# A change to a kernel

A Trainium2 kernel in raw Bass. Each change is traced through the code before it is run; then its result is given, and at the end why.

## The inputs

From the reference program:

~~~python
D_MODEL = 1024
BATCH = 1
SEQ = 1024
DEPTH = 1
SB_HEADS = 16
SB_HEAD_DIM = 64
SB_WIDTH = SB_HEADS * SB_HEAD_DIM
SB_BLOCK = 128
GLA_HEADS = 4
GLA_KEY_WIDTH = D_MODEL // 2
GLA_VALUE_WIDTH = D_MODEL
GLA_DK = GLA_KEY_WIDTH // GLA_HEADS
GLA_DV = GLA_VALUE_WIDTH // GLA_HEADS
GLA_GATE_RANK = 16
GLA_GATE_TAU = 16.0
GLA_CHUNK = 64
D_FF = -(-8 * D_MODEL // (3 * 256)) * 256
RMS_EPS = 1e-6
IN_SIZES = (SB_WIDTH, SB_WIDTH, SB_WIDTH,
            GLA_KEY_WIDTH, GLA_KEY_WIDTH, GLA_VALUE_WIDTH, GLA_VALUE_WIDTH, GLA_GATE_RANK,
            D_MODEL, D_MODEL)
IN_WIDTH = sum(IN_SIZES)
kernel_name = "hybrid_stickbreak_gla_gated_block"
_drawn_inputs = setup_inputs
def setup_inputs(seed: int = 0) -> dict:
    key = jax.random.key(seed)
    ks = jax.random.split(key, 16)
    f32 = jnp.float32
    nrm = lambda k, shape, fan_in: jax.random.normal(k, shape, f32) * (fan_in ** -0.5)
    gain = lambda k, shape: 1.0 + 0.02 * jax.random.normal(k, shape, f32)
    return {
        "x": jax.random.normal(ks[0], (BATCH, SEQ, D_MODEL), f32),
        "norm1_g": gain(ks[1], (DEPTH, D_MODEL)),
        "w_in": nrm(ks[2], (DEPTH, D_MODEL, IN_WIDTH), D_MODEL),
        "sb_q_norm_g": gain(ks[3], (DEPTH, SB_HEAD_DIM)),
        "sb_k_norm_g": gain(ks[4], (DEPTH, SB_HEAD_DIM)),
        "gla_gate_w2": nrm(ks[5], (DEPTH, GLA_GATE_RANK, GLA_KEY_WIDTH), GLA_GATE_RANK),
        "gla_gate_b": 0.1 * jax.random.normal(ks[6], (DEPTH, GLA_KEY_WIDTH), f32),
        "gla_out_norm_g": gain(ks[7], (DEPTH, GLA_DV)),
        "w_branch_sb": nrm(ks[8], (DEPTH, SB_WIDTH, D_MODEL), SB_WIDTH),
        "w_branch_gla": nrm(ks[9], (DEPTH, GLA_VALUE_WIDTH, D_MODEL), GLA_VALUE_WIDTH),
        "w_out": nrm(ks[10], (DEPTH, D_MODEL, D_MODEL), D_MODEL),
        "norm2_g": gain(ks[11], (DEPTH, D_MODEL)),
        "w_ffn_gate": nrm(ks[12], (DEPTH, D_MODEL, D_FF), D_MODEL),
        "w_ffn_up": nrm(ks[13], (DEPTH, D_MODEL, D_FF), D_MODEL),
        "w_ffn_down": nrm(ks[14], (DEPTH, D_FF, D_MODEL), D_FF),
    }
def setup_inputs(seed=0):
    import zlib
    import numpy as np
    out = dict(_drawn_inputs(seed))
    spreads = {}
    factors = {'norm1_g': 3.243,
     'sb_q_norm_g': 22.578,
     'sb_k_norm_g': 29.11,
     'gla_gate_b': 3.792,
     'gla_out_norm_g': 8.0,
     'norm2_g': 11.349}
    for name, (base, spread) in spreads.items():
        noise = np.random.default_rng([zlib.crc32(name.encode()), seed]).standard_normal(out[name].shape)
        drawn = base * np.exp(spread * noise) if base else spread * noise
        out[name] = __import__('jax').numpy.asarray(drawn.astype(out[name].dtype))
    for name, factor in factors.items():
        out[name] = (out[name] * factor).astype(out[name].dtype)
    return out
~~~

## The kernel

This version passes the check below. Parts that the changes do not touch are left out, as marked.

~~~python
from contextlib import ExitStack
import numpy as np
import concourse.bass as bass
from concourse import mybir
F32 = mybir.dt.float32
F32R = mybir.dt.float32r
I32 = mybir.dt.int32
BF16 = mybir.dt.bfloat16
ALU = mybir.AluOpType
ACT = mybir.ActivationFunctionType
AX_X = mybir.AxisListType.X
ds = bass.ds
P = 128
S = 1024
D = 1024
KT = D // P
TT = S // P
HALF = 512
NH = S // HALF
EPS = 1e-6
SB_HEADS, SB_DH = 16, 64
# ... lines 22 to 26 left out
TAU = 16.0
# ... lines 28 to 31 left out
def need(eng, sem, value):
    if isinstance(value, int) and value <= 0:
        return
    eng.wait_ge(sem, value)
class Chain:
    def __init__(self, eng, sem):
        self.eng, self.sem, self.base, self.n = eng, sem, 0, 0
# ... lines 39 to 48 left out
class Weights:
    def __init__(self, nc, ctx, name, ring):
        self.nc, self.ring, self.base = nc, ring, 0
        sb = lambda n, dt: ctx.enter_context(nc.sbuf_tensor(f"{name}_{n}", [P, ring, D], dt))
        sem = lambda n: ctx.enter_context(nc.semaphore(f"{name}_{n}"))
        self.ones = ctx.enter_context(nc.sbuf_tensor(f"{name}_ones", [P, 64], F32))
# ... lines 55 to 58 left out
    def prime_pool(self, pool):
        self.nc.gpsimd.memset(self.ones[:], 1.0).then_inc(self.rounded, 1)
        pool.wait_ge(self.rounded, 1)
        pool.sem_inc(self.ready, self.ring)
# ... lines 63 to 72 left out
    def split(self, pool, lot, step, done=None):
# ... lines 74 to 79 left out
        self.nc.gpsimd.tensor_scalar(hi[:, 64:D], raw[:, 64:D], 1.0, 0.0, ALU.mult, ALU.add).then_inc(self.rounded, 1)
        pool.wait_ge(self.rounded, self.base + lot + step + 2)
        for at in (slice(0, D // 2), slice(D // 2, D)):
# ... lines 83 to 90 left out
def project_part(nc, acc, wt, xt, half, part, parts):
    (w_hi, w_lo), (x_hi, x_lo) = wt, xt
    steps = [(a, b, k) for a, b in ((w_hi, x_hi), (w_hi, x_lo), (w_lo, x_hi)) for k in range(KT)]
    per = len(steps) // parts
    ins = None
    for n in range(part * per, (part + 1) * per):
        a, b, k = steps[n]
        ins = nc.tensor.matmul(acc, a[:, k, :], b[:, k, half * HALF:(half + 1) * HALF],
                               start=(n == 0), stop=(n == len(steps) - 1))
    return ins
def constants(nc, ctx):
    sb = lambda n, shape, dt: ctx.enter_context(nc.sbuf_tensor(n, shape, dt))
    c = {
        "ident": sb("ident", [P, P], F32), "ident_b": sb("ident_b", [P, P], BF16),
# ... lines 105 to 128 left out
    for _ in range(3):
        rsqrt_newton(nc, chain, ms, y, u)
def norm_transposed(nc, c, name, src, x, g_all, ssq, gain, hT, W, following):
# ... lines 132 to 135 left out
    with ExitStack() as ctx:
        sb = lambda n, shape, dt=F32: ctx.enter_context(nc.sbuf_tensor(f"{name}_{n}", shape, dt))
        sem = lambda n: ctx.enter_context(nc.semaphore(f"{name}_{n}"))
# ... lines 139 to 141 left out
        bank = [ctx.enter_context(nc.psum_tensor(f"{name}_t{i}", [P, 4, P], F32)) for i in range(BANKS)]
# ... lines 143 to 147 left out
        t_done = sem("t_done")
# ... lines 149 to 153 left out
        with nc.Block() as block:
            @block.sync
            def _(sp):
# ... lines 157 to 163 left out
            def _(act):
# ... lines 165 to 170 left out
                def high(i):
                    for half in range(2):
                        act.wait_ge(t_done, 2 * i + half + 1)
                        nc.scalar.copy(block_of(h_hi, i, half), bank[(2 * i + half) % BANKS][:]).then_inc(hi_done, 1)
# ... lines 175 to 184 left out
            def _(pool):
# ... lines 186 to 190 left out
            def _(dve):
                chain = Chain(dve, dve_step)
                dve.sem_inc(lo_done, BANKS)
# ... lines 194 to 199 left out
                def scale(i):
# ... lines 201 to 204 left out
                def low(i):
                    for half in range(2):
                        dve.wait_ge(hi_done, 2 * i + half + 1)
                        nc.vector.tensor_tensor(block_of(h_lo, i, half), bank[(2 * i + half) % BANKS][:],
                                                block_of(h_hi, i, half), ALU.subtract).then_inc(lo_done, 1)
# ... lines 210 to 218 left out
            def _(pe):
                pe.wait_ge(const_made, CONSTANTS)
                for i in range(TT):
                    pe.wait_ge(xg_ready, i + 1)
                    for half in range(2):
# ... lines 224 to 227 left out
                            ins = nc.tensor.transpose(bank[u][:, q, :], xg[:, i, k * P:(k + 1) * P], c["ident"][:])
                        ins.then_inc(t_done, 1)
SLOTS = 32
SCORE_SLOT = [0, 1, 2, 3, 4, 5, 6, 7, 9, 11, 12, 13, 14, 15, 16, 17]
SCORE_STEPS = [(hh, tb) for hh in range(2) for tb in range(TT)]
WEIGHT_STEPS = [(hh, g, j) for hh in range(2) for g in range(NH) for j in range(4 * g + 4)]
WEIGHT_SLOT = list(range(6, 10)) + list(range(11, 31))
NSC, NWT = len(SCORE_STEPS), len(WEIGHT_STEPS)
# ... lines 236 to 247 left out
BRANCH_SLOT = 22
BRANCH_TILES = 6
BRANCH_RING = 3
# ... lines 251 to 257 stand in the diff
        ps = lambda n, shape: ctx.enter_context(nc.psum_tensor(f"sb_{n}", shape, F32))
        sem = lambda n: ctx.enter_context(nc.semaphore(f"sb_{n}"))
        qs = [sb(f"qs{e}", [P, S], F32R) for e in range(2)]
        kh = [sb(f"kh{e}", [P, S], F32R) for e in range(2)]
        kl = [sb(f"kl{e}", [P, S], F32R) for e in range(2)]
        k_new = sb("k_new", [P, S], F32)
        q_st = sb("q_st", [P, 2, S], F32R)
        k_st = sb("k_st", [P, 2, S], F32R)
        sq = sb("sq", [P, NH, HALF], F32)
        gains = sb("gains", [P, 2], F32)
        ms = sb("ms", [P, 2, TT * 2], F32)
# ... lines 269 to 279 stand in the diff
        o_low = sb("o_low", [SB_DH, HALF], F32)
        og = sb("og", [P, BRANCH_RING, S], F32)
        G = [ps(f"g{h}", [P, HALF]) for h in range(NH)]
        Z = [z0, ps("z1", [P, S])]
        T = ps("t", [P, HALF])
        O = ps("o", [P, HALF])
        g_loaded, gains_made = sem("g_loaded"), sem("gains_made")
        g_done = [sem(f"g_done{h}") for h in range(NH)]
        g_free = [sem(f"g_free{h}") for h in range(NH)]
        sq_ready = sem("sq_ready")
        k_rs_ready = sem("k_rs_ready")
        q_scale_ready = sem("q_scale_ready")
        q_high, k_high = sem("q_high"), sem("k_high")
        split_done = sem("split_done")
# ... lines 294 to 302 stand in the diff
        vt_done = sem("vt_done")
        v_high = sem("v_high")
        v_ready = sem("v_ready")
        av_done = sem("av_done")
        o_free = sem("o_free")
# ... lines 308 to 312 left out
        g_uses = lambda it: 7 + 7 * it
        t_uses = lambda it: NWT * it
        def rows_used(it, e, tb):
            before = WEIGHT_STEPS.index((0, tb // 4, tb)) + 1
            return t_uses(it) + before + (NWT if e == 1 else NWT // 2)
# ... lines 318 to 325 left out
        with nc.Block() as block:
            @block.sync
            def _(sp):
# ... lines 329 to 346 left out
                def send_gate(half, use, row):
                    sp.wait_ge(g_free[half], use + 2)
# ... lines 349 to 352 left out
                def send_o(it):
                    sp.wait_ge(o_free, 4 * it + 5)
                    sp.dma_start(osb_t[ds(it * P, P), :], ot[:]).then_inc(ot_out, 16)
# ... lines 356 to 382 left out
                sp.wait_ge(z_done, NSC * PAIRS)
# ... lines 384 to 391 left out
            @block.gpsimd
            def _(pool):
                W.split(pool, 0, 1)
# ... lines 395 to 409 stand in the diff
                    else:
                        splits = {0: (5, 0), 10: (6, 1), 19: (7, 3), 25: (8, 6)}
                    for s in range(SLOTS):
# ... lines 413 to 420 stand in the diff
                pe.sem_inc(av_done, 2)
                pe.sem_inc(t_done, NWT)
                def fill(it_units, step, eighth, use):
# ... lines 424 to 426 left out
                    if part == 0:
                        pe.wait_ge(g_free[half], use + 1)
# ... lines 429 to 431 left out
                def mean_squares(prep, x, half, use):
                    pe.wait_ge(sq_ready, 4 * prep + 2 * x + half + 1)
                    pe.wait_ge(g_free[half], use + 1)
# ... lines 435 to 438 left out
                def spread_k_rs(prep, half, use):
                    pe.wait_ge(k_rs_ready, prep + 1)
                    pe.wait_ge(g_free[half], use + 1)
                    for t in range(TT // 2):
                        ins = nc.tensor.transpose(G[half][:, t * P:(t + 1) * P], k_rs[:, half * (TT // 2) + t, :],
                                                  c["ident"][:])
                    ins.then_inc(g_done[half], 1)
# ... lines 446 to 452 stand in the diff
                        fill(0, step, eighth, (0, 2, 5)[step])
                    if step < 2:
                        for half in range(NH):
# ... lines 456 to 461 left out
                for eighth in range(8):
                    fill(0, 3, eighth, 6)
                def scores(it, n):
# ... lines 465 to 471 stand in the diff
                    q = qs[e][:, tb * P:(tb + 1) * P]
                    for a in range(0, width, HALF):
                        b = min(a + HALF, (width + 255) // 256 * 256)
                        nc.tensor.matmul(z[:, a:b], q, kh[e][:, a:b], start=True, stop=False)
                        nc.tensor.matmul(z[:, a:b], q, kl[e][:, a:b], start=False, stop=(b < width))
                    nc.tensor.matmul(z[:, width - P:width], c["ident_b"][:], c["not_before"][:],
                                     start=False, stop=True).then_inc(z_done, 1)
                def transposes(it, m, last):
                    e, g, j = WEIGHT_STEPS[m]
# ... lines 481 to 487 stand in the diff
                    for tb in range(first, 4 * g + 4):
                        ins = nc.tensor.transpose(bank[:, (tb - 4 * g) * P:(tb - 4 * g + 1) * P],
                                                  rows[g][:, tb - 4 * g, j * P:(j + 1) * P], c["ident"][:])
                    ins.then_inc(t_done, 1)
                def weigh(it, m):
                    e, g, j = WEIGHT_STEPS[m]
                    a = max(j - 4 * g, 0) * P
                    if j == 0:
                        pe.wait_ge(o_free, 4 * it + 2 * e + g + 1)
                    pe.wait_ge(lo_ready, t_uses(it) + m + 2)
# ... lines 498 to 504 left out
                        both()
                        nc.tensor.matmul(o, v[:, j, e, 0], lo, start=False, stop=False).then_inc(av_done, 1)
# ... lines 507 to 513 stand in the diff
                        at = slice(half * HALF, (half + 1) * HALF)
                        for n, (wp, xp) in enumerate(((0, 0), (0, 1), (1, 0))):
                            nc.tensor.matmul(Z[0][:, at], w[wp][:, k, :], hT[xp][:, k, at],
                                             start=(k == 0 and n == 0), stop=False)
                def body(it, last):
                    for s in range(SLOTS):
# ... lines 520 to 526 stand in the diff
                        if not last and s in MS_SLOT and s not in MS_AFTER:
                            squares(MS_SLOT.index(s))
                        if not last and s in SPREAD_SLOT and s not in SPREAD_AFTER:
                            spread(SPREAD_SLOT.index(s))
                        at = LAST_FILL.index(s) if last and s in LAST_FILL else s
# ... lines 532 to 538 stand in the diff
                        if not last and s in SPREAD_AFTER:
                            spread(SPREAD_SLOT.index(s))
                        if done is not None:
                            weigh(it, done)
                        if last and 0 <= s - BRANCH_SLOT < BRANCH_TILES:
# ... lines 544 to 556 stand in the diff
                    nc.scalar.activation(sq[:, half, :], G[half][:], ACT.Square, scale=SB_DH ** -0.5).then_inc(sq_ready, 1)
                def high_q(prep, half):
                    need(act, stacked, 16 * STACKS * prep)
                    nc.scalar.copy(q_st[:, 0, half * HALF:(half + 1) * HALF], G[half][:]).then_inc(q_high, 1)
                def high_k(prep, half, use):
                    act.wait_ge(g_free[half], use + 2)
# ... lines 563 to 571 stand in the diff
                        act.wait_ge(av_done, used)
                    nc.scalar.copy(v[:, 4 * part:4 * part + 4, :, 0, :], v_block(part)).then_inc(v_high, 1)
                def gate(n_done, half, use):
                    act.wait_ge(g_done[half], use + 1)
                    act.wait_ge(gs_out, 16 * (NH * n_done + 1))
                    nc.scalar.activation(sq[:, half, :], G[half][:], ACT.Sigmoid).then_inc(g_free[half], 1)
                for half in range(NH):
                    square(half, 0)
                for half in range(NH):
                    square(half, 2)
                    high_q(0, half)
# ... lines 583 to 589 stand in the diff
                    gate(0, half, 6)
                def sigmoids(it, n):
                    e, tb = SCORE_STEPS[n]
# ... lines 593 to 604 stand in the diff
                    act.wait_ge(t_done, t_uses(it) + m + 1 + NWT)
                    act.wait_ge(av_done, NWT * it + m + 1)
                    nc.scalar.copy(wt_hi[:, m % 2, a:HALF], weight_bank(m, last)[:, a:HALF]).then_inc(hi_ready, 1)
                def copy_o(it, e, g):
                    m = WEIGHT_STEPS.index((e, g, 4 * g + 3))
                    act.wait_ge(av_done, 2 + NWT * it + m + 1)
                    nc.scalar.copy(o_low[:], O[SB_DH:P, :]).then_inc(half_copied, 1)
                def branch_high(i):
                    act.wait_ge(og_in[i % BRANCH_RING], 16 * (i // BRANCH_RING + 1))
                    nc.scalar.copy(hT[0][:, i, :], og[:, i % BRANCH_RING, :]).then_inc(og_high, 1)
                def body(it, last):
                    for s in range(SLOTS):
# ... lines 617 to 621 left out
                        if not last:
                            if s in (4, 8):
                                if s == 4:
                                    act.wait_ge(gs_out, 16 * (NH * (it + 1) + 1))
                                square(s // 4 - 1, g_uses(it))
                            if s in (12, 16):
                                square(s // 4 - 3, g_uses(it) + 2)
                                high_q(it + 1, s // 4 - 3)
# ... lines 630 to 636 stand in the diff
                                gate(it + 1, 0, g_uses(it) + 6)
                        elif s - 1 in LAST_FILL[3::4]:
                            i = LAST_FILL[3::4].index(s - 1)
                            gate(PAIRS + i // 2, i % 2, g_uses(it) + i // 2)
# ... lines 641 to 644 left out
                    if not last:
                        high_v(it + 1, 1, NWT * (it + 1) + 2)
                        gate(it + 1, 1, g_uses(it) + 6)
                rounds(act, PAIRS, body)
# ... lines 649 to 658 stand in the diff
                def copy_k(prep, half, use):
                    dve.wait_ge(sq_ready, 4 * prep + half + 1)
                    nc.vector.tensor_copy(k_new[:, half * HALF:(half + 1) * HALF], G[half][:]
                                          ).then_inc(g_free[half], 1)
                def low_q(prep, half):
                    dve.wait_ge(q_high, NH * prep + half + 1)
                    at = slice(half * HALF, (half + 1) * HALF)
                    nc.vector.tensor_tensor(q_st[:, 1, at], G[half][:], q_st[:, 0, at], ALU.subtract
                                            ).then_inc(g_free[half], 1)
                def copy_ms(x, half, use):
                    dve.wait_ge(g_done[half], use + 1)
                    nc.vector.tensor_reduce(ms[:, x, TT * half:TT * (half + 1)],
                                            G[half][:].rearrange("p (h d) -> p h d", d=SB_DH), AX_X, ALU.add
                                            ).then_inc(g_free[half], 1)
                def k_root(prep, use, part):
                    if part == 0:
                        chain.enter(SB_CHAIN * prep)
                        for half in range(NH):
                            dve.wait_ge(g_free[half], use + 2)
                        chain.link(nc.vector.tensor_scalar(ms[:, 0, :], ms[:, 0, :], EPS, None, ALU.add))
                        rsqrt_guess(nc, chain, ms[:, 0, :], rms[:, 0, :])
                    rsqrt_newton(nc, chain, ms[:, 0, :], rms[:, 0, :], tmp[:])
                def repeat_k_rs():
                    nc.vector.tensor_copy(k_rs[:].rearrange("p t (e d) -> p (t e) d", e=2),
                                          rms[:, 0, :, None].to_broadcast([P, TT * 2, SB_DH])).then_inc(k_rs_ready, 1)
                def q_root(use):
                    for half in range(NH):
# ... lines 686 to 695 stand in the diff
                    at = slice(half * HALF, (half + 1) * HALF)
                    nc.vector.scalar_tensor_tensor(k_new[:, at], k_new[:, at], gains[:, 0:1], G[half][:],
                                                   ALU.mult, ALU.mult).then_inc(g_free[half], 1)
                def low_k(prep, half):
                    dve.wait_ge(k_high, NH * prep + half + 1)
                    at = slice(half * HALF, (half + 1) * HALF)
                    nc.vector.tensor_tensor(k_st[:, 1, at], k_new[:, at], k_st[:, 0, at], ALU.subtract
                                            ).then_inc(split_done, 1)
                def sum_o(it, e, g):
                    dve.wait_ge(half_copied, 4 * it + 2 * e + g + 1)
# ... lines 706 to 713 stand in the diff
                    nc.vector.tensor_tensor(at[1], v_block(part), at[0], ALU.subtract).then_inc(v_ready, 1)
                for half in range(NH):
                    copy_k(0, half, 0)
# ... lines 717 to 724 left out
                    copy_ms(1, half, 3)
                for half in range(NH):
                    scale_k(half, 4)
# ... lines 728 to 741 stand in the diff
                    dve.wait_ge(hi_ready, t_uses(it) + m + 1)
                    nc.vector.tensor_tensor(wt_lo[:, m % 2, a:HALF], weight_bank(m, last)[:, a:HALF], wt_hi[:, m % 2, a:HALF],
                                            ALU.subtract).then_inc(lo_ready, 1)
                def branch_low(i):
                    dve.wait_ge(og_high, i + 1)
                    nc.vector.tensor_tensor(hT[1][:, i, :], og[:, i % BRANCH_RING, :], hT[0][:, i, :], ALU.subtract
                                            ).then_inc(og_low, 1)
                def body(it, last):
                    for s in range(SLOTS):
# ... lines 751 to 755 left out
                        if not last:
# ... lines 757 to 760 left out
                            if s in (11, 12, 13):
                                k_root(it + 1, g_uses(it) + 1, s - 11)
                            if s == 13:
                                repeat_k_rs()
                            if s in MS_SLOT:
                                i = MS_SLOT.index(s)
                                copy_ms(i // 2, i % 2, g_uses(it) + 2 * (i // 2) + 1)
                            if s in SCALE_SLOT:
# ... lines 769 to 774 stand in the diff
                                q_root(g_uses(it) + 3)
                        if done is not None and WEIGHT_STEPS[done][2] == 4 * WEIGHT_STEPS[done][1] + 3:
                            sum_o(it, *WEIGHT_STEPS[done][:2])
                        if last and 0 <= s - SPLIT_SLOT < KT:
# ... lines 779 to 784 stand in the diff
LEVELS = 8
GLA_UNITS = 6
GLA_TILES = GLA_UNITS * (GLA_HEADS + 1)
# ... lines 788 to 795 left out
def linear_attention(nc, c, hT, w_in, w2, gate_b, out_gain, ogla_t, gates_t, W, following, tail, tail_out):
    with ExitStack() as ctx:
        sb = lambda n, shape, dt=F32: ctx.enter_context(nc.sbuf_tensor(f"gla_{n}", shape, dt))
        ps = lambda n, shape: ctx.enter_context(nc.psum_tensor(f"gla_{n}", shape, F32))
        sem = lambda n: ctx.enter_context(nc.semaphore(f"gla_{n}"))
# ... lines 801 to 817 left out
        vt = sb("vt", [P, 2, S])
# ... lines 819 to 827 left out
        G = [ps(f"g{h}", [P, HALF]) for h in range(NH)]
        SC = ps("s", [P, LEVELS, P])
        O = [ps(f"o{b}", [P, HALF]) for b in range(2)]
# ... lines 831 to 839 left out
        g_free = [sem(f"g_free{h}") for h in range(NH)]
# ... lines 841 to 849 left out
        t_done, t_free = sem("t_done"), sem("t_free")
        o_done, o_free = sem("o_done"), sem("o_free")
# ... lines 852 to 857 left out
        g_uses = lambda it: 7 + (GLA_UNITS + 1) * it
# ... lines 859 to 865 left out
        with nc.Block() as block:
            @block.sync
            def _(sp):
# ... lines 869 to 898 left out
            def _(pool):
# ... lines 900 to 929 left out
            def _(pe):
                def fill(lot, step, eighth, use):
# ... lines 932 to 934 left out
                    if part == 0:
                        pe.wait_ge(g_free[half], use + 1)
# ... lines 937 to 939 left out
                def transpose_v(n, use):
# ... lines 941 to 944 left out
                        ins = nc.tensor.transpose(T[:, q * P:(q + 1) * P], vt[:, d, j * P:(j + 1) * P], c["ident"][:])
                    ins.then_inc(t_done, 1)
# ... lines 947 to 954 left out
                def next_logits(prep, half, use):
                    pe.wait_ge(w2_ready, prep + 1)
                    pe.wait_ge(g_free[half], use + 1)
                    at = slice(half * HALF, (half + 1) * HALF)
                    nc.tensor.matmul(G[half][:], w2_h[:], lr_st[:, at], start=True, stop=True).then_inc(g_done[half], 1)
                def low_rank():
                    pe.wait_ge(cleared, 3)
                    pe.wait_ge(lr_split, 2)
                    for half in range(NH):
                        pe.wait_ge(g_free[half], 2)
                        steps = [(part, k) for part in hT for k in range(KT)]
# ... lines 966 to 980 left out
                def scores(it, ch):
# ... lines 982 to 985 left out
                    nc.tensor.transpose(T[:, 0:P], k_out[:, at], c["ident"][:]).then_inc(t_done, 1)
# ... lines 987 to 991 left out
                def outputs(it, ch):
                    at, o = slice(ch * P, (ch + 1) * P), O[ch % 2][:, 0:GLA_DV]
                    pe.wait_ge(o_free, CHUNKS * it + ch + 1)
# ... lines 995 to 1004 left out
                def transpose_o(it, n):
# ... lines 1006 to 1012 left out
                    ins.then_inc(t_done, 1)
                def body(it, last):
                    for s in range(GLA_SLOTS):
# ... lines 1016 to 1021 left out
                        if not last:
                            if s in LOGIT_SLOT:
                                next_logits(it + 1, LOGIT_SLOT.index(s), g_uses(it) + 1)
                            if s in V_SLOT_GLA:
                                n = V_SLOT_GLA.index(s)
                                if n == 0:
                                    for half in range(NH):
                                        pe.wait_ge(g_free[half], use_of(it, 3) + 2)
# ... lines 1030 to 1034 left out
            def _(act):
                for sem_ in (o_free, o_free, ssq_ready):
                    act.sem_inc(sem_, 1)
                def copy_vt(d, half, use):
                    act.wait_ge(g_done[half], use + 1)
                    nc.scalar.copy(vt[:, d, half * HALF:(half + 1) * HALF], G[half][:]).then_inc(g_free[half], 1)
                def copy_r(d, half, use):
                    act.wait_ge(g_done[half], use + 1)
                    nc.scalar.copy(RT[:, d, half * HALF:(half + 1) * HALF], G[half][:]).then_inc(g_free[half], 1)
                def sigmoid_r(d):
                    nc.scalar.activation(vt[:, d, :], RT[:, d, :], ACT.Sigmoid).then_inc(r_sig, 1)
                def copy_v(n, use):
                    d, cg = n // 2, n % 2
                    act.wait_ge(t_done, use + 1)
                    nc.scalar.copy(V[:, 4 * cg:4 * cg + 4, d * P:(d + 1) * P],
                                   T[:].rearrange("p (j n) -> p j n", j=4)).then_inc(t_free, 1)
                def log_sigmoid(prep, use):
# ... lines 1052 to 1055 left out
                    nc.scalar.activation(e, e, ACT.Exp, scale=-1.0).then_inc(abs_ready, 1)
# ... lines 1057 to 1062 left out
                def next_exp(prep):
                    act.wait_ge(abs_ready, abs_uses(prep) + 2)
                    nc.scalar.activation(decay[:, 0, :], decay[:, 0, :], ACT.Exp, scale=-1.0).then_inc(abs_ready, 1)
# ... lines 1066 to 1068 left out
                def exponential(prep, task):
# ... lines 1070 to 1074 left out
                    nc.scalar.activation(e, C[:] if task == 0 else e, ACT.Exp,
                                         scale=1.0 / TAU).then_inc(e_ready, 1)
# ... lines 1077 to 1081 left out
                for half in range(NH):
                    at = slice(half * HALF, (half + 1) * HALF)
                    act.wait_ge(g_free[half], 3)
                    nc.scalar.copy(lr_st[0:LR, at], lr_t[:, at]).then_inc(lr_high, 1)
                    nc.scalar.copy(lr_st[64:64 + LR, at], lr_t[:, at]).then_inc(lr_stacked, 1)
# ... lines 1087 to 1100 left out
                def copy_kt(it, ch):
                    act.wait_ge(t_done, t_uses(it) + ch + 1)
                    nc.scalar.copy(kt[:, ch % 2, :], T[:, 0:P]).then_inc(t_free, 1)
                def copy_o(it, ch):
                    act.wait_ge(o_done, CHUNKS * it + ch + 1)
                    nc.scalar.copy(obuf[:, ch, :], O[ch % 2][:, 0:GLA_DV]).then_inc(o_free, 1)
                    act.wait_ge(o_free, CHUNKS * it + ch + 3)
# ... lines 1108 to 1110 left out
                def send_gate(n, half, use):
# ... lines 1112 to 1117 left out
                    nc.scalar.activation(dst[:, at], G[half][:], ACT.Sigmoid).then_inc(g_free[half], 1)
                    act.wait_ge(g_free[half], use + 2)
                    act.dma_start(gates_t[(10 + n) * P:(11 + n) * P, at], dst[:, at]).then_inc(out, 16)
                def body(it, last):
                    for s in range(GLA_SLOTS):
# ... lines 1123 to 1126 left out
                        if s in (1, 4):
                            if s == 1:
                                for half in range(NH):
                                    act.wait_ge(g_free[half], g_uses(it) + 1)
# ... lines 1131 to 1162 left out
            def _(dve):
                chain = Chain(dve, dve_step)
                for sem_ in (g_free[0], g_free[1], s_free, st_free):
                    dve.sem_inc(sem_, 1)
# ... lines 1167 to 1173 left out
                nc.vector.tensor_tensor(w2_st[64:P, :], w2_raw[64:P, :], w2_st[64:P, :], ALU.subtract).then_inc(w2_split, 1)
                dve.wait_ge(w2_split, 2)
                def stack_low_rank(half):
                    at = slice(half * HALF, (half + 1) * HALF)
                    dve.wait_ge(lr_half, half + 1)
                    nc.vector.tensor_tensor(lr_t[:, at], G[half][0:LR, :], lr_part[:, at], ALU.add).then_inc(g_free[half], 1)
                    dve.wait_ge(g_free[half], 3)
# ... lines 1181 to 1184 left out
                def copy_q(half, use):
                    dve.wait_ge(g_done[half], use + 1)
                    nc.vector.tensor_scalar(q_new[:, half * HALF:(half + 1) * HALF], G[half][:], GLA_DK ** -0.5,
                                            None, ALU.mult).then_inc(g_free[half], 1)
                def copy_k(half, use):
                    dve.wait_ge(g_done[half], use + 1)
                    nc.vector.tensor_copy(k_new[:, half * HALF:(half + 1) * HALF], G[half][:]
                                          ).then_inc(g_free[half], 1)
# ... lines 1193 to 1195 left out
                def cumulate(prep, use):
# ... lines 1197 to 1201 left out
                    nc.vector.tensor_scalar(e1, flat, gb_h[:], 0.0, ALU.add, ALU.min).then_inc(s_free, 1)
# ... lines 1203 to 1358 left out
    at = t % (TT // 2)
# ... lines 1360 to 1364 left out
def merge_and_project(nc, o_t, osb_out, gates_t, weights, w_out, x, y, y_in, gla_parts, gla_acc, W, merged, ssq, next_gain, gain_in,
# ... lines 1366 to 1371 left out
    with ExitStack() as ctx:
        sb = lambda n, shape, dt=F32: ctx.enter_context(nc.sbuf_tensor(f"mp_{n}", shape, dt))
        sem = lambda n: ctx.enter_context(nc.semaphore(f"mp_{n}"))
# ... lines 1375 to 1378 left out
        ps = lambda n: ctx.enter_context(nc.psum_tensor(f"mp_{n}", [P, HALF], F32))
# ... lines 1380 to 1397 left out
        def steps(eng, prologue, step):
# ... lines 1399 to 1403 left out
        with nc.Block() as block:
            @block.sync
            def _(sp):
# ... lines 1407 to 1438 left out
            def _(pool):
                def step(i, u, last):
# ... lines 1441 to 1443 left out
                    if last:
                        W.split(pool, 6 * i, 5 + 3 * u, (pe_done, base(j) + 2 * NH))
                        pool.wait_ge(gain_in, 16)
                        for t in range(POOL_WEIGHTED):
                            pool.wait_ge(out_free, tile_done(t))
                            rows, gain, dst = by_quarter(y[:, t, :]), by_quarter(gain_all[:]), xg_tile(xg, t)
# ... lines 1450 to 1454 left out
            def _(act):
# ... lines 1456 to 1471 left out
                def scale(t):
# ... lines 1473 to 1488 left out
            def _(dve):
# ... lines 1490 to 1526 left out
                def add(bank, o, done):
# ... lines 1528 to 1557 left out
            def _(pe):
# ... lines 1559 to 1580 left out
                def out_products(bank, o, b, n, start, stop):
                    hi, lo = W.hi[:, n % 2, :], W.lo[:, n % 2, :]
                    rows, cols = slice(o // NH * P, (o // NH + 1) * P), slice((o % NH) * HALF, (o % NH + 1) * HALF)
# ... lines 1584 to 1619 left out
def norm_and_feed_forward(nc, c, ssq, y, g_all, xg, work, raw_g, raw_in, w_gate, w_up, w_down, out):
# ... lines 1621 to 1632 left out
    G, U = 0, 1
    with ExitStack() as ctx:
        sb = lambda n, shape, dt=F32, stack=ctx: stack.enter_context(nc.sbuf_tensor(f"ff_{n}", shape, dt))
        sem = lambda n: ctx.enter_context(nc.semaphore(f"ff_{n}"))
# ... lines 1637 to 1659 left out
        ps = lambda n: ctx.enter_context(nc.psum_tensor(f"ff_{n}", [P, HALF], F32))
# ... lines 1661 to 1696 left out
        with nc.Block() as block:
            @block.sync
            def _(sp):
# ... lines 1700 to 1722 left out
            def _(pool):
# ... lines 1724 to 1793 left out
            def _(act):
                def scale(tile):
# ... lines 1796 to 1894 left out
            def _(dve):
# ... lines 1896 to 1976 left out
                def add(n, ch):
# ... lines 1978 to 2007 left out
            def _(pe):
                def flip(bank, tile, x):
                    for q in range(KH):
                        ins = nc.tensor.transpose(tr[bank][:, q, :], xg_tile(xg, tile)[:, x, q, :], c["ident"][:])
# ... lines 2012 to 2057 left out
                def down_block(ch):
                    for n, (nh, t) in enumerate(D_GROUPS):
# ... lines 2060 to 2066 left out
                        rows = slice(t % 4 * P, (t % 4 + 1) * P)
# ... lines 2068 to 2083 left out
def layer(nc, x, norm1_g, w_in, sb_q_norm_g, sb_k_norm_g, gla_gate_w2, gla_gate_b, gla_out_norm_g,
# ... lines 2085 to 2088 left out
    with ExitStack() as ctx:
        sb = lambda stack, n, shape, dt=F32: stack.enter_context(nc.sbuf_tensor(n, shape, dt))
# ... lines 2091 to 2098 left out
        with ExitStack() as branches:
            W = Weights(nc, branches, "w", 2)
            g_all = sb(branches, "g_all", [P, D])
            ot = g_all
            ot_out = branches.enter_context(nc.semaphore("sb_ot_out"))
            ot_read = branches.enter_context(nc.semaphore("gla_ot_read"))
            with ExitStack() as heads:
# ... lines 2106 to 2116 left out
                z0 = heads.enter_context(nc.psum_tensor("z0", [P, S], F32))
# ... lines 2118 to 2143 left out
~~~

## The check

Each version is built for the chip and then run in the instruction-level simulator with its race detector on. The run must end, and the outputs must be finite and agree with the reference within bounds. A version can fail by a data race, a semaphore race, a deadlock, NaN or inf, wrong values, a read of memory that it has not written, or a refusal by the build. The simulator fills memory that was never written with NaN and refuses most reads of bytes that still belong to an earlier tile.

## Change 1, to the kernel above

~~~diff
--- before.py
+++ after.py
@@ -251,7 +251,7 @@
 SPREAD_AFTER = [14, 18]
 SCALE_SLOT = [14, 19]
 HIGH_K_SLOT = [15, 20]
-SCORE_AFTER = 1
+SCORE_AFTER = (1,)
 def stick_breaking(nc, c, hT, w_in, qk_gains, osb_t, gates_t, W, following, ot, ot_out, ot_read, ogla_t, z0, y, y_in):
     with ExitStack() as ctx:
         sb = lambda n, shape, dt: ctx.enter_context(nc.sbuf_tensor(f"sb_{n}", shape, dt))
@@ -269,11 +269,11 @@
         rms = sb("rms", [P, 2, TT * 2], F32)
         tmp = sb("tmp", [P, TT * 2], F32)
         k_rs = sb("k_rs", [P, TT, P], F32)
-        q_scale = sb("q_scale", [P, 2, TT * 2], F32)
-        vt = sb("vt", [P, S], F32)
+        q_scale = sb("q_scale", [P, TT * 2], F32)
+        vt = sb("vt", [P, S + 1], F32)
+        steps = k_rs[:].rearrange("p t c -> p (t c)")
+        ends = sb("ends", [SB_DH, 2, TT], F32)
         v = sb("v", [P, TT, 2, 2, SB_DH], F32R)
-        rest = sb("rest", [P, 2, S + 1], F32)
-        beta = sb("beta", [P, 2, S], F32)
         rows = [sb(f"rows{g}", [P, 4, HALF * (g + 1)], F32) for g in range(NH)]
         wt_hi = sb("wt_hi", [P, 2, HALF], F32R)
         wt_lo = sb("wt_lo", [P, 2, HALF], F32R)
@@ -294,9 +294,10 @@
         half_copied = sem("half_copied")
         stacked = sem("stacked")
         z_done = sem("z_done")
-        z_free = sem("z_free")
-        row_ready = sem("row_ready")
+        rest_ready = sem("rest_ready")
         scanned = sem("scanned")
+        vt_copied = sem("vt_copied")
+        ends_ready = sem("ends_ready")
         t_done = sem("t_done")
         hi_ready = sem("hi_ready")
         lo_ready = sem("lo_ready")
@@ -395,15 +396,6 @@
                 W.split(pool, 0, 2, (g_done[1], 1))
                 W.split(pool, 0, 3, (g_done[1], 3))
                 W.split(pool, 0, 4, (g_done[1], 6))
-                for _ in range(2):
-                    pool.sem_inc(row_ready, 1)
-                def weights(it, n):
-                    e, tb = SCORE_STEPS[n]
-                    width = (tb + 1) * P
-                    pool.wait_ge(scanned, NSC * it + n + 1)
-                    pool.wait_ge(t_done, rows_used(it, e, tb))
-                    nc.gpsimd.tensor_tensor(rows[tb // 4][:, tb % 4, 0:width], beta[:, n % 2, 0:width],
-                                            rest[:, n % 2, 1:width + 1], ALU.mult).then_inc(row_ready, 1)
                 def body(it, last):
                     if last:
                         splits = {0: (5, 0), LAST_FILL[7] + 2: (6, 1), LAST_FILL[15] + 2: (7, 2)}
@@ -413,8 +405,6 @@
                         if s in splits:
                             step, uses = splits[s]
                             W.split(pool, units(it), step, (g_done[1], g_uses(it) + uses))
-                        if s - 1 in SCORE_SLOT:
-                            weights(it, SCORE_SLOT.index(s - 1))
                 rounds(pool, PAIRS, body)
             @block.tensor
             def _(pe):
@@ -446,7 +436,7 @@
                 def transpose_v(part, copied):
                     pe.wait_ge(g_free[part], copied)
                     for j in range(4 * part, 4 * part + 4):
-                        ins = nc.tensor.transpose(Z[1][:, j * P:(j + 1) * P], vt[:, j * P:(j + 1) * P], c["ident"][:])
+                        ins = nc.tensor.transpose(Z[1][:, j * P:(j + 1) * P], steps[:, j * P:(j + 1) * P], c["ident"][:])
                     ins.then_inc(vt_done, 1)
                 for step in range(3):
                     for eighth in range(8):
@@ -465,7 +455,7 @@
                     e, tb = SCORE_STEPS[n]
                     if n == 0:
                         pe.wait_ge(stacked, 16 * STACKS * (it + 1))
-                    pe.wait_ge(z_free, NSC * it + n + 1)
+                    pe.wait_ge(scanned, NSC * it + n + 1)
                     if n == 1:
                         pe.wait_ge(v_ready, 2 * (it + 1))
                     z, width = Z[n % 2], (tb + 1) * P
@@ -481,7 +471,7 @@
                     bank = weight_bank(m, last)
                     first = max(j, 4 * g)
                     if j == 0:
-                        pe.wait_ge(row_ready, 2 + NSC * it + 8 * e + 4 * g + 4)
+                        pe.wait_ge(scanned, 2 + NSC * it + 8 * e + 4 * g + 4)
                     if last and m == TAIL_STEP:
                         pe.wait_ge(g_free[0], g_uses(it) + LAST_GATES + 1)
                     pe.wait_ge(lo_ready, t_uses(it) + m + (0 if last and m >= TAIL_STEP else 1))
@@ -507,7 +497,7 @@
                 def branch_tile(it, k):
                     if k == 0:
                         W.take(pe, units(it), 6)
-                        pe.wait_ge(z_free, 2 + NSC * it + NSC - 1)
+                        pe.wait_ge(scanned, 2 + NSC * it + NSC - 1)
                     pe.wait_ge(og_low, k + 1)
                     w = W.tile(6)
                     for half in range(NH):
@@ -520,7 +510,7 @@
                         m, done = step_in(s), step_in(s - 1)
                         if m is not None:
                             transposes(it, m, last)
-                        if s in SCORE_SLOT and s != SCORE_AFTER:
+                        if s in SCORE_SLOT and s not in SCORE_AFTER:
                             scores(it, SCORE_SLOT.index(s))
                         squares = lambda i: mean_squares(it + 1, i // 2, i % 2, g_uses(it) + 2 * (i // 2) + 1)
                         spread = lambda i: spread_k_rs(it + 1, i, g_uses(it) + 4)
@@ -532,7 +522,7 @@
                         u, eighth = slot_of_unit(at)
                         if s in LAST_FILL if last else u < 4:
                             fill(units(it), FIRST_UNITS + u, eighth, g_uses(it) + (u if last else (0, 2, 5, 6)[u]))
-                        if s == SCORE_AFTER:
+                        if s in SCORE_AFTER:
                             scores(it, SCORE_SLOT.index(s))
                         if not last and s in MS_AFTER:
                             squares(MS_SLOT.index(s))
@@ -544,13 +534,11 @@
                             branch_tile(it, s - BRANCH_SLOT)
                         if not last and s in V_SLOT:
                             if s == V_SLOT[0]:
-                                pe.wait_ge(z_free, NSC * (it + 1) + 2)
+                                pe.wait_ge(scanned, NSC * (it + 1) + 2)
                             transpose_v(V_SLOT.index(s), g_uses(it) + 7)
                 rounds(pe, PAIRS, body)
             @block.scalar
             def _(act):
-                for sem_ in (z_free, z_free):
-                    act.sem_inc(sem_, 1)
                 act.sem_inc(gs_out, 16)
                 def square(half, use):
                     act.wait_ge(g_done[half], use + 1)
@@ -563,9 +551,10 @@
                     need(act, stacked, 16 * STACKS * prep)
                     at = slice(half * HALF, (half + 1) * HALF)
                     nc.scalar.copy(k_st[:, 0, at], k_new[:, at]).then_inc(k_high, 1)
-                def copy_vt(half, use):
+                def copy_vt(prep, half, use):
                     act.wait_ge(g_done[half], use + 1)
-                    nc.scalar.copy(vt[:, half * HALF:(half + 1) * HALF], G[half][:]).then_inc(g_free[half], 1)
+                    need(act, ends_ready, 2 * prep)
+                    nc.scalar.copy(vt[:, 1 + half * HALF:1 + (half + 1) * HALF], G[half][:]).then_inc(vt_copied, 1)
                 def high_v(prep, part, used=None):
                     act.wait_ge(vt_done, 2 * prep + part + 1)
                     if used is not None:
@@ -583,7 +572,7 @@
                 for half in range(NH):
                     high_k(0, half, 4)
                 for half in range(NH):
-                    copy_vt(half, 5)
+                    copy_vt(0, half, 5)
                 for part in range(2):
                     high_v(0, part)
                 for half in range(NH):
@@ -593,12 +582,9 @@
                     if n == 0:
                         act.wait_ge(q_scale_ready, it + 1)
                     act.wait_ge(z_done, NSC * it + n + 1)
-                    act.wait_ge(row_ready, NSC * it + n + 1)
                     width = (tb + 1) * P
-                    scale = [q_scale[:, x, 2 * tb + e:2 * tb + e + 1] for x in range(2)]
-                    nc.scalar.activation(rest[:, n % 2, 0:width], Z[n % 2][:, 0:width], ACT.Sigmoid, scale=scale[0])
-                    nc.scalar.activation(beta[:, n % 2, 0:width], Z[n % 2][:, 0:width], ACT.Sigmoid,
-                                         scale=scale[1]).then_inc(z_free, 1)
+                    nc.scalar.activation(Z[n % 2][:, 0:width], Z[n % 2][:, 0:width], ACT.Sigmoid,
+                                         scale=q_scale[:, 2 * tb + e:2 * tb + e + 1]).then_inc(rest_ready, 1)
                 def wt_high(it, m, last):
                     e, g, j = WEIGHT_STEPS[m]
                     a = max(j - 4 * g, 0) * P
@@ -630,7 +616,7 @@
                             if s in HIGH_K_SLOT:
                                 high_k(it + 1, HIGH_K_SLOT.index(s), g_uses(it) + 4)
                             if s in (20, 24):
-                                copy_vt((s - 20) // 4, g_uses(it) + 5)
+                                copy_vt(it + 1, (s - 20) // 4, g_uses(it) + 5)
                             if s == V_SLOT[1] + 1:
                                 high_v(it + 1, 0, NWT * it + (NWT - 4) + 2)
                             if s == 28:
@@ -649,10 +635,10 @@
             @block.vector
             def _(dve):
                 chain = Chain(dve, dve_step)
-                for sem_ in (g_free[0], g_free[1], lo_ready, o_free):
+                for sem_ in (g_free[0], g_free[1], lo_ready, o_free, scanned, scanned):
                     dve.sem_inc(sem_, 1)
                 dve.sem_inc(ot_out, 16)
-                nc.vector.memset(rest[:], 1.0)
+                nc.vector.memset(vt[:, 0:1], 0.0).then_inc(vt_copied, 1)
                 dve.wait_ge(g_loaded, 64)
                 nc.vector.tensor_tensor(gains[:, 0:1], gains[:, 0:1], gains[:, 1:2], ALU.mult).then_inc(gains_made, 1)
                 dve.wait_ge(gains_made, 1)
@@ -686,10 +672,8 @@
                         dve.wait_ge(g_free[half], use + 2)
                     chain.link(nc.vector.tensor_scalar(ms[:, 1, :], ms[:, 1, :], EPS, None, ALU.add))
                     rsqrt(nc, chain, ms[:, 1, :], rms[:, 1, :], tmp[:])
-                    for x in range(2):
-                        ins = nc.vector.tensor_scalar(q_scale[:, x, :], rms[:, 1, :], (-1, 1)[x] * SB_DH ** -0.5,
-                                                      None, ALU.mult)
-                    ins.then_inc(q_scale_ready, 1)
+                    nc.vector.tensor_scalar(q_scale[:], rms[:, 1, :], -(SB_DH ** -0.5), None, ALU.mult
+                                            ).then_inc(q_scale_ready, 1)
                     assert chain.n == SB_CHAIN
                 def scale_k(half, use):
                     dve.wait_ge(g_done[half], use + 1)
@@ -706,8 +690,22 @@
                     if e == 0 and g == 0:
                         dve.wait_ge(ot_read, 16 * NH)
                         dve.wait_ge(ot_out, 16 * (it + 1))
-                    nc.vector.tensor_tensor(ot[e * SB_DH:(e + 1) * SB_DH, g * HALF:(g + 1) * HALF],
-                                            O[0:SB_DH, :], o_low[:], ALU.add).then_inc(o_free, 1)
+                    dve.wait_ge(ends_ready, 2 * (it + 1))
+                    for tb in range(4 * g, 4 * g + 4):
+                        at = slice((tb - 4 * g) * P, (tb - 4 * g + 1) * P)
+                        ins = nc.vector.scalar_tensor_tensor(ot[e * SB_DH:(e + 1) * SB_DH, tb * P:(tb + 1) * P],
+                                                             O[0:SB_DH, at], ends[:, e, tb:tb + 1], o_low[:, at],
+                                                             ALU.add, ALU.add)
+                    ins.then_inc(o_free, 1)
+                def differ(prep, half, use):
+                    dve.wait_ge(vt_copied, 1 + 2 * prep + half + 1)
+                    at = slice(half * HALF, (half + 1) * HALF)
+                    nc.vector.tensor_tensor(steps[:, at], vt[:, at], G[half][:], ALU.subtract
+                                            ).then_inc(g_free[half], 1)
+                def take_ends(prep):
+                    dve.wait_ge(o_free, 4 * prep + 1)
+                    for e in range(2):
+                        nc.vector.tensor_copy(ends[:, e, :], vt[e * SB_DH:(e + 1) * SB_DH, P::P]).then_inc(ends_ready, 1)
                 def low_v(prep, part):
                     dve.wait_ge(v_high, 2 * prep + part + 1)
                     at = [v[:, 4 * part:4 * part + 4, :, x, :] for x in range(2)]
@@ -728,14 +726,19 @@
                 for half in range(NH):
                     low_k(0, half)
                 q_root(3)
+                for half in range(NH):
+                    differ(0, half, 5)
+                take_ends(0)
                 for part in range(2):
                     low_v(0, part)
                 def row(it, n):
                     e, tb = SCORE_STEPS[n]
-                    width, b = (tb + 1) * P, n % 2
-                    dve.wait_ge(z_free, 2 + NSC * it + n + 1)
-                    back = rest[:, b, width - 1::-1] if width == S + 1 else rest[:, b, 0:width][:, ::-1]
-                    nc.vector.tensor_tensor_scan(back, back, back, 1.0, ALU.mult, ALU.bypass).then_inc(scanned, 1)
+                    width = (tb + 1) * P
+                    dve.wait_ge(rest_ready, NSC * it + n + 1)
+                    dve.wait_ge(t_done, rows_used(it, e, tb))
+                    nc.vector.tensor_tensor_scan(rows[tb // 4][:, tb % 4, 0:width][:, ::-1], Z[n % 2][:, 0:width][:, ::-1],
+                                                 W.ones[:, 0:1].to_broadcast([P, width]), 1.0, ALU.mult, ALU.bypass
+                                                 ).then_inc(scanned, 1)
                 def wt_low(it, m, last):
                     e, g, j = WEIGHT_STEPS[m]
                     a = max(j - 4 * g, 0) * P
@@ -769,6 +772,8 @@
                                 scale_k(SCALE_SLOT.index(s), g_uses(it) + 4)
                             if s in HIGH_K_SLOT:
                                 low_k(it + 1, HIGH_K_SLOT.index(s))
+                            if s in (20, 24):
+                                differ(it + 1, (s - 20) // 4, g_uses(it) + 5)
                             if s == V_SLOT[1] + 1:
                                 low_v(it + 1, 0)
                             if s == 29:
@@ -779,6 +784,7 @@
                             branch_low(s - SPLIT_SLOT)
                     if not last:
                         low_v(it + 1, 1)
+                        take_ends(it + 1)
                 rounds(dve, PAIRS, body)
 GLA_SLOTS = 48
 CHUNKS = S // P
~~~

### Trace

1. Hunks in order.
- `SCORE_AFTER` becomes a tuple, and its two users become `in` tests.
- `q_scale` loses an axis. `vt` grows to S+1 columns. `steps` is a flat view of `k_rs`. `ends` [64,2,8] is new. `rest` and `beta` go.
- `z_free` and `row_ready` go. `rest_ready`, `vt_copied` and `ends_ready` come. `scanned` starts at 2.
- Pool loses `weights`.
- PE: `transpose_v` reads `steps`. The waits on `z_free` and `row_ready` become waits on `scanned`.
- ACT: `copy_vt` writes `vt[:, 1+...]` and increments `vt_copied`. `sigmoids` works in place in Z.
- DVE: column 0 of `vt` is zeroed, there is one `q_scale` product, `sum_o` adds `ends`, `differ` and `take_ends` are new, and `row` scans from Z into `rows`.

2. Algebra. With R_j the product of rest over i >= j, the old weight was beta_j * R_{j+1} = R_{j+1} - R_j. Summing by parts gives sum_j R_j (v_{j-1} - v_j) + v_{width-1}, with v_{-1} = 0. `differ` computes `vt[:, at]` minus `G[half]`; since `vt` is shifted by one, this is v_{j-1} - v_j. `P::P` over 1025 columns names 128, 256, ..., 1024, eight elements, which are v_127, ..., v_1023 and fit `ends[:, e, :]`. Masked columns of the diagonal block have rest 1, so their terms telescope from v_{width-1} down to v_{t-1}. Row 0 gives 0 through the zeroed column. The sign -(64^-0.5) equals the old x=0 scale. Does the difference form lose too much? R and the differences still go through the high/low split with three products and FP32 accumulation, so the error stays near FP32 size. Values hold.

3. Operands. The scan reads Z in PSUM and `W.ones[:, 0:1]` in SBUF, so there is only one PSUM tensor input. Its second operand is bypassed, as in the old scan. `sum_o` reads O from PSUM and `o_low` and `ends` from SBUF, all starting at partition 0. In `take_ends`, a single input moves from partition 64 to 0. ACT writes FP32 back to Z, and the Trainium skill's PSUM page allows 4-byte writes by ScalarE. The removed buffers take 8200 + 8192 bytes per partition; the additions are far smaller.

4. `W.ones`: `prime_pool` memsets it, waits on `rounded`, then raises `ready`. Pool splits follow, PE takes those tiles, and DVE works after PE's `g_done`. The bytes are therefore written before the first scan.

5. Z ring. PE `scores(it, n)` waits `scanned >= 16*it+n+1`. For n=2, it=0 that is 3, the two initial credits plus scan 0, which frees Z[0]. For n=15 it is 16, scans through 13. ACT waits `z_done` and DVE waits `rest_ready` n+1, so PE, ACT and DVE take each bank in turn. `transpose_v` waits 16*(it+1)+2, all scans. `branch_tile` waits 2+15 within the last trip, scans through n=14, the last user of Z[0]. The bank conflict question closes.

6. `rows`. `transposes` at j=0 waits `2 + NSC*it + 8*e + 4*g + 4`: for e=1, g=1 that is 2+16, all rows. In the other direction, `row` waits `t_done >= rows_used`. For e=1, tb=4: `before` is 9, plus 24, and the initial credit is 24, so transpose m=8 must be complete. For e=0 it is the previous trip's second head. Overwrites are covered.

7. Can that wait, moved from Pool to DVE, close a cycle? Row n=12 is scored at slot 14, and m=8 is transposed at slot 15. `transposes(8)` needs `lo_ready` 9, which is the initial 1 plus lows 0..7, and low 7 belongs to slot 14. If DVE issues `wt_low` of slot 14 before `row(12)`, or issues `row` one slot later, PE reaches slot 15. Rows 13, 14 and 15 (slots 15, 16, 17) need m=9, 10, 11 (slots 16, 17, 18), with lows 8, 9, 10 from slots 15, 16, 17, the same distance. If `row` came first in the same slot, DVE would wait on PE and PE on DVE. The deciding lines 751 to 755 are left out, so this cannot be settled on the page; nothing printed shows the bad order.

8. Other PE waits on that path: `weigh(6)` in slot 14 needs `lo_ready` 8, low 6. `spread` at 14 needs `k_rs_ready` from DVE slot 13. `scores(14)` needs scan 12, whose requirement is PE slot 15. The fill at slot 16, needing `scale_k(0)` from slot 14, comes after that slot's `transposes`. No further cycle appears.

9. `vt`. `copy_vt(prep)` waits `ends_ready` 2*prep, so the earlier `take_ends` has finished reading. `differ(0,0)` waits 2 on `vt_copied`: memset plus first copy. Could both ACT copies meet it without the memset? The memset is ahead of `copy_k` on DVE's strict FIFO, and ACT's `copy_vt` depends through G on DVE's later releases. Its increment therefore precedes both copies. Half 0 reads columns 0..511 while the second copy writes 513..1024; half 1 reads 512..1023 after both. In use 5 G is released only by `differ`, once per half, so `g_uses(it) + 7` still names the right use.

10. `steps` over `k_rs`. Before `differ(half)`, DVE has passed `scale_k(half)`, which waits `g_done` of the spread, so PE has finished reading that half. `repeat_k_rs` at slot 13 of the next trip comes after `low_v(it, 1)`, which follows `v_high`, which follows `vt_done`. Both reuse directions close.

11. Prologue and slots 20 to 24. The use-5 fill ends half 0 at slot 19 and half 1 at slot 23. ACT copies at 20 and 24, DVE differs at 20 and 24, and PE's use 6 starts half 0 at 24 and half 1 at 28. In the prologue, `scale_k` frees G for use 5, ACT copies, `differ` frees it, and PE transposes. No loop.

12. `ends`. `take_ends(it+1)` waits `o_free` 4*(it+1)+1, the initial 1 plus four sums per trip, and weight slots end at 30, so the last sum is at 31 in the same body. `sum_o` waits `ends_ready` 2*(it+1). Only the last of four adds carries `o_free`; DVE is strict FIFO, so the earlier adds are ahead of it. ACT rewrites `o_low` after `av_done`, which follows PE's `o_free` wait.

13. Forecast. No certain fault is found. The riskiest access is the scan of Z into `rows`; its data orders close through `rest_ready`, `scanned` and `rows_used`. The residual risk is a deadlock if the unprinted DVE slot order puts `row` before `wt_low`. A pass is the likelier result.

Verdict before the run: it passes the check (chance of passing: 73 in 100).

### Result

The version passed the check. It also gave the right result on a Trainium2 chip.

## Why change 1 passed

A near version failed with a data race:

~~~text
RaceCondition: Single-core race (core 0)
WRITE(sb_ends) without proper synchronization with prior op READ(sb_ends) which is DVE instruction #689, but this WRITE is only synchronized with DVE instructions through #688.
[cut]
~~~

From that version to this one:

~~~diff
--- before.py
+++ after.py
@@ -704,4 +704,5 @@
                                             ).then_inc(g_free[half], 1)
                 def take_ends(prep):
+                    dve.wait_ge(o_free, 4 * prep + 1)
                     for e in range(2):
                         nc.vector.tensor_copy(ends[:, e, :], vt[e * SB_DH:(e + 1) * SB_DH, P::P]).then_inc(ends_ready, 1)
@@ -783,6 +784,6 @@
                             branch_low(s - SPLIT_SLOT)
                     if not last:
+                        low_v(it + 1, 1)
                         take_ends(it + 1)
-                        low_v(it + 1, 1)
                 rounds(dve, PAIRS, body)
 GLA_SLOTS = 48
~~~

The easiest place to break is the reuse of `ends`. In `sum_o`, four `scalar_tensor_tensor` adds read `ends[:, e, tb:tb + 1]`, and only the last carries `then_inc(o_free, 1)`. The last `sum_o` of a trip falls in slot 31, because `WEIGHT_SLOT` ends at 30 and `done`, if DVE sets it as the printed PE line does, is `step_in(s - 1)`; the DVE line is left out. `take_ends(it + 1)` then overwrites `ends` on the same engine.

The line that orders them is `dve.wait_ge(o_free, 4 * prep + 1)`. With `prep` = it+1 it asks for the one initial credit plus four increments in each of the trips 0 to it, so it cannot pass before the last add of the last sum completes.

The near version lacks that wait, and calls `take_ends` straight after the slot loop. Its message says the write of `sb_ends` is ordered only through DVE instruction #688, while the read is #689; #689 is likely the first of the last sum's four adds. The message supplies the rule: issue order on DVE did not count as completion. The Trainium skill's Vector page agrees for a read after a write on one engine, and does not measure this write after a read. Moving `low_v(it + 1, 1)` forward gives no wait on `o_free`; its `v_high` wait concerns ACT. Either edit alone: not run.

The trace in hindsight. The forecast was right. Step 12 decided it: it put the last sum at slot 31 and counted `o_free` as "the initial 1 plus four sums per trip", which is exactly the order the near version lacked. Step 13 names the scan into `rows` as riskiest, though the near run failed at `ends`.



Step 7 rested on the left-out DVE slot order and said so; the pass settles that no deadlock arose in the simulator run. Step 11's slot numbers for the fills lean on the unprinted `slot_of_unit`. Step 2's claim that the error "stays near FP32 size" was argued rather than computed; the result shows only that the values are within the bounds.

To carry over. When a change adds a small buffer that one DVE instruction reads and a later DVE instruction overwrites, look for a wait on the last reader's completion semaphore and recount its value with the initial credits; queue order alone did not satisfy the race detector here.
